# A change to a kernel

A Trainium2 kernel in raw Bass. Each change is traced through the code before it is run; then its result is given, and at the end why.

## The inputs

From the reference program:

~~~python
D_MODEL = 1024
BATCH = 1
SEQ = 512
DEPTH = 1
GRID_W = 64
PLE_DIM = 256
ATT_HEADS = 8
ATT_KV_HEADS = 2
HEAD_DIM = 128
Q_BLOCK = 128
ROPE_THETA = 10000.0
DN_HEADS = 8
DN_DK = 128
DN_DV = 128
CONV_K = 5
CHUNK = 64
EPS = 1e-6
ATT_W = ATT_HEADS * HEAD_DIM
KV_W = ATT_KV_HEADS * HEAD_DIM
DN_KW = DN_HEADS * DN_DK
DN_VW = DN_HEADS * DN_DV
IN_SIZES = (ATT_W, KV_W, KV_W, ATT_W,
            DN_KW, DN_KW, DN_VW, 2 * DN_HEADS, 2 * DN_HEADS, DN_VW,
            D_MODEL, D_MODEL)
IN_W = ATT_W + 2 * KV_W + ATT_W + 2 * DN_KW + DN_VW + 4 * DN_HEADS + DN_VW + 2 * D_MODEL
CTX_LEN = 256
GLA_HEADS = 4
GLA_DK = 64
GLA_DV = 128
GLA_WIDTH = GLA_HEADS * GLA_DV
GATE_RANK = 16
GATE_NORMALIZER = 16.0
POOL_WINDOWS = (2, 4, 8, 16)
POOL_GROUP = 128
POOL_WIDTH = POOL_GROUP * len(POOL_WINDOWS)
MIX_WIDTH = GLA_WIDTH + POOL_WIDTH
Q_COLS = GLA_HEADS * GLA_DK
K_COLS = GLA_HEADS * GLA_DK
V_COLS = GLA_WIDTH
G_COLS = GLA_WIDTH
A_COLS = 2 * GATE_RANK
OFF_K = Q_COLS
def setup_inputs(seed=0):
    out = dict(first_inputs(seed))
    for name, value in second_inputs(seed + 1).items():
        if name != "x":
            out[name + "_2"] = value
    return out
def setup_inputs(seed=0):
    import zlib
    import numpy as np
    out = dict(_drawn_inputs(seed))
    spreads = {}
    factors = {'q_norm': 7.639,
     'k_norm': 8.0,
     'ple_norm': 3.0,
     'norm1_g_2': 3.633,
     'b_decay_2': 3.991,
     'gla_norm_g_2': 23.201,
     'pool_scale_2': 15.747,
     'dn_norm': 5.037,
     'norm_post': 3.817,
     'norm2_g_2': 8.0}
    for name, (base, spread) in spreads.items():
        noise = np.random.default_rng([zlib.crc32(name.encode()), seed]).standard_normal(out[name].shape)
        drawn = base * np.exp(spread * noise) if base else spread * noise
        out[name] = __import__('jax').numpy.asarray(drawn.astype(out[name].dtype))
    for name, factor in factors.items():
        out[name] = (out[name] * factor).astype(out[name].dtype)
    return out
~~~

## The kernel

This version passes the check below. Parts that the changes do not touch are left out, as marked.

~~~python
import itertools
from contextlib import ExitStack
import numpy as np
import concourse.bass as bass
from concourse import mybir
F32 = mybir.dt.float32
U32 = mybir.dt.uint32
ALU = mybir.AluOpType
ACT = mybir.ActivationFunctionType
AXX = mybir.AxisListType.X
P = 128
SEQ, DM = 512, 1024
NT = SEQ // P
KC = DM // P
EPS = 1e-6
HD = 128
# ... lines 17 to 151 left out
def laid_out(inputs):
# ... lines 153 to 157 left out
    wide = [(name, col, n) for _, name, col, n in weight_order()[0] if n != 32]
# ... lines 159 to 166 left out
    kept = set(a) - {name for name, _, _ in wide} - {"p", "norm_pre", "dn_norm", "norm1_g_2", "norm2_g_2",
# ... lines 168 to 171 left out
class Lane:
# ... lines 173 to 181 left out
    def did(self, ins, sem=None, also=()):
        sem = self.chain if sem is None else sem
        ins.then_inc(sem, 1)
# ... lines 185 to 188 left out
    def go(self, ins, sem=None):
        sem = self.chain if sem is None else sem
        ins.then_inc(sem, 1)
# ... lines 192 to 211 left out
        for table, before in ((self.raised, self.at[0]), (self.followed, self.at[1])):
# ... lines 213 to 217 left out
def build(nc, a, out, dumps):
    ctx = ExitStack()
    with ctx:
# ... lines 221 to 478 left out
        READ = (1, 2, 0, 3)
# ... lines 480 to 491 left out
        psv = ctx.enter_context(nc.psum_tensor("psv", [P, 4, 512], F32))
        pss = ctx.enter_context(nc.psum_tensor("pss", [P, 4, 512], F32))
        names = """chain_v chain_s chain_p phase full_v free_v full_s free_s w_used ld_const ld_vecs ld_rope
# ... lines 495 to 529 left out
        slot_of, before, turn_of, last = [], [], [], {}
# ... lines 531 to 541 left out
        at_key = {key: n for n, (key, _, _, _) in enumerate(weights)}
        def slot_view(n):
            _, _, kc, m = weights[n]
# ... lines 545 to 602 left out
        def quarter(v, k, n):
            return v[:, 4 * k:4 * k + 4, n * HALF_T:(n + 1) * HALF_T]
# ... lines 605 to 674 left out
        def _(sp):
# ... lines 676 to 678 left out
            def stream_to(key):
                while True:
                    n = issued[0]
                    k, src, _, _ = weights[n]
                    if before[n] >= 0:
                        sp.wait_ge(s["w_used"], before[n] + 1)
# ... lines 685 to 688 left out
            def load_win(n, x, part=0, parts=1):
                k = n % RING
                c = slice(part * KC // parts, (part + 1) * KC // parts)
# ... lines 692 to 775 left out
            sp.wait_ge(s["w_used"], len(weights))
# ... lines 777 to 796 left out
            load_wout(2, 1)
            rounds = rounds_of(sp)
            with sp.Fori(0, rounds) as r:
                def next_win(n):
                    for part in range(pieces[n]):
                        sp.wait_ge(s["win_used"], r * FREED + (freed_by[n - RING] - pieces[n] + 1 + part))
                        if n == NP - 1:
                            load_win_halves(n)
                        else:
                            for x in range(2):
                                load_win(n, x, part, pieces[n])
                def next_wout(n, used):
                    sp.wait_ge(s["wout_used"], r * NP + used)
                    for x in range(2):
                        if n != RING or (x, 0) not in wout_early:
                            load_wout(n, x)
                next_win(RING)
                for n in range(RING + 1, NP - 2):
                    next_win(n)
                    next_wout(n - 1, n - RING)
                next_wout(NP - 3, NP - 2 - RING)
                next_win(NP - 2)
                next_wout(NP - 2, NP - 1 - RING)
                next_win(NP - 1)
                next_wout(NP - 1, NP - RING)
                with sp.If(r + 1 < rounds):
                    for x, c in wout_early:
                        load_wout_early(x, c)
                    for k in range(RING):
                        used = max(n for n in range(NP) if n % RING == k) + 1
                        sp.wait_ge(s["win_used"], r * FREED + freed_by[used - 1])
                        for part in range(pieces[k]):
                            for x in range(2):
                                load_win(k, x, part, pieces[k])
                        sp.wait_ge(s["wout_used"], r * NP + used)
                        for x in range(2):
                            sp.dma_start(wout[2 * k + x], wout_src[k, x]).then_inc(s["ld_wout", k], 16)
            sp.wait_ge(s["win_used"], last_of(sp) * 4 + 3)
            def x3_again(t):
                sp.dma_start(x3[:, t, :], x3_dram[t * P:(t + 1) * P, :]).then_inc(s["ld_tile", t], 16)
            for t in READ[:2]:
                x3_again(t)
            for k in range(2):
                sp.wait_ge(s[f"st_y{k}"], rounds * (NP // 2 * 16) + 16 * (1 - k))
            for t in READ:
                if t in READ[2:]:
                    x3_again(t)
                for k in range(2):
                    sp.dma_start(ygat[:, k, t, :], y_dram[k * SEQ + t * P:k * SEQ + (t + 1) * P, :])\
                        .then_inc(s["ld_tile", t], 16)
            for n, t in enumerate(END):
                sp.wait_ge(s["out_ready"], n + 1)
                sp.dma_start(out[0, t * P:(t + 1) * P, :], x3[:, t, :]).then_inc(s["ld_out"], 16)
            for name, ap in dumps:
                sp.dma_start(name, ap).then_inc(s["ld_out"], 16)
            sp.wait_ge(s["ld_out"], 16 * (NT + len(dumps)))
        @block.tensor
        def _(pe):
            L = Lane(pe, None)
            jobs = {"v": 0, "s": 0}
            banks = {"v": psv, "s": pss}
            at_slot = [0]
            mm, tr = nc.tensor.matmul, nc.tensor.transpose
            def bank(r):
                n = jobs[r]
                if n >= 4:
                    pe.wait_ge(s["free_" + r], n - 3)
                jobs[r] += 1
                return banks[r][:, n % 4, :]
            def slot(key):
                n = at_slot[0]
                assert weights[n][0] == key, (weights[n][0], key)
# ... lines 869 to 878 stand in the diff
                pe.wait_ge(s["phase"], 4 * n)
# ... lines 880 to 890 stand in the diff
                product(o[:, 0:n], [(w[:, c, j * P:(j + 1) * P], src[:, c, :]) for c in range(kc)])\
                    .then_inc(s["full_" + r], 1)
            def token_tile(r, w, t, src, c0=0, n=WC, kc=KC):
                o = bank(r)
                product(o[:, 0:n], [(src[:, c, t * P:(t + 1) * P], w[:, c, c0:c0 + n]) for c in range(kc)])\
                    .then_inc(s["full_" + r], 1)
            def seven(u, x, part, term, first=False, by_token=False, lower=lambda: None, w=None):
                assert jobs["v"] == SEVEN_JOB[u], (u, jobs["v"])
                if w is None:
                    assert [at_slot[0], at_slot[0] + 1] == seven_slots(u), (u, at_slot[0])
                    w = [slot((SEVEN[u][0], SEVEN[u][1] + j)) for j in range(2)]
                a11, a12, a22 = w[0][:, 0:4, :], w[0][:, 4:8, :], w[1][:, 4:8, :]
                s1, s2, s4 = part
                s3 = w[1][:, 0:4, :]
                by, v = TERM_SET[u][0], 4 * TERM_SET[u][1]
                terms_in = s["term_q_ready"] if by == "q" else s["term_ready"]
                def half(o, l, r, new, sig):
                    if by_token:
                        l, r = r, l
                    for j in range(2):
                        for c in range(4):
# ... lines 912 to 917 stand in the diff
                    lower()
                    half(one_, a12, quarter(x, 1, 0), False, "full_v")
                one_ = bank("v")
                half(one_, a11, quarter(x, 0, 0), True, "mid_ready")
                if first:
                    corner_done()
                two = bank("v")
                pe.wait_ge(s["part_ready"], 4 * u + 2)
                pe.wait_ge(terms_in, v + 2)
                half(two, s2, term[1], True, "mid_ready")
                three = bank("v")
                half(three, s1, term[0], True, "mid_ready")
                if not first:
                    corner_done()
                pe.wait_ge(s["part_ready"], 4 * u + 3)
                pe.wait_ge(terms_in, v + 3)
                pe.wait_ge(s["add_ready"], 2 * u + 1)
# ... lines 935 to 955 stand in the diff
                    turn(r, [v[:, c * P:(c + 1) * P] for c in range(c0, c0 + 4)])
            ada = [0, 0]
            def ada_rows():
                w = [slot(("ada", ada[0] + n)) for n in range(2)]
                o = bank("s")
                for c in range(KC):
# ... lines 962 to 967 stand in the diff
            def ada_turn():
                L.need(s["row_ready"])
                o = bank("s")
                for j in range(2):
                    m = mm(o[:, 4 * j:4 * j + 4], arow[:, ada[1] % 2, j * P:(j + 1) * P], fold_pair, start=True,
                           stop=True)
                m.then_inc(s["full_s"], 1)
                ada[1] += 1
            pe.wait_ge(s["ld_const"], 16)
            o = bank("s")
            for c in range(KC):
                if c % 2 == 0:
                    L.need(s["sq_ready"])
                k = 32 * (c % 4)
                m = mm(o[k:k + 32, :], ones[:, 0:32], xsq[:, c, :], start=(c < 4), stop=(c >= 4))
            m.then_inc(s["full_s"], 1)
            L.need(s["row_ready"])
            o = bank("s")
            for t in range(NT):
                m = mm(o[:, t:t + 1], xsq[:, 0, t * P:(t + 1) * P], fold[:, 0:1], start=True, stop=True)
            m.then_inc(s["full_s"], 1)
            L.need(s["xn_ready"])
            for n in range(2):
                o = bank("v")
                for t in range(2):
                    m = mm(o[:, t * P:(t + 1) * P], ss[:, 2 * n + t:2 * n + t + 1].broadcast_to([P, P]), ident,
                           start=True, stop=True)
                m.then_inc(s["full_v"], 1)
            L.need(s["hT_ready"])
            seven(0, hT, part_q, term_q, True, by_token=True, lower=lambda: L.need(s["hT_ready"]))
            L.need(s["hT_ready"], 2)
            pe.wait_ge(s["ld_const"], 32)
            for u in range(1, 3):
                seven(u, hT, part_q, term_q, by_token=True)
            w = slot("dbda")
            strips(bank("s"), w, hT, SEQ).then_inc(s["full_s"], 1)
            used()
            for t in range(NT):
                if t == 1:
                    L.need(s["dbp_ready"])
                    o = bank("v")
                    for k in range(NT):
                        for x in range(2):
                            m = mm(o[HX[x], k * 32:(k + 1) * 32], dbp[:, chunk(k, x)], fold, start=True, stop=True)
                    m.then_inc(s["full_v"], 1)
                if t % 2 == 0:
                    w = slot(("az", t // 2))
                    feature_tile("s", w, 0, hT)
                    feature_tile("s", w, 1, hT)
                    used()
                ada_rows()
                L.need(s["rope_ready"])
                for h0, n in ((0, 4), (4, 4), (8, 2)):
                    turn("s", [atok[:, t, h * HD:(h + 1) * HD] for h in range(h0, h0 + n)])
                ada_turn()
            L.need(s["qkT_ready"], 12)
            pe.wait_ge(s["raw_ready"], 3 * 3)
            assert jobs["s"] == S_ATT
            for what, i in steps:
                h, t = divmod(i, NT)
                if what == "scores":
                    mm(bank("s"), qkT[:, h, t * P:(t + 1) * P], qkT[:, NH + h // (NH // NKV), :], start=True,
                       stop=True).then_inc(s["full_s"], 1)
                elif what == "turn":
                    L.need(s["probsn_ready"])
                    turn("s", [pb[:, i % 4, k * P:(k + 1) * P] for k in range(NT)])
                elif what == "ada_rows":
                    ada_rows()
                elif what == "ada_turn":
                    ada_turn()
                elif what == "head":
                    L.need(s["pT_ready"], NT)
                    kv = 1280 + (i // (NH // NKV)) * HD
# ... lines 1041 to 1056 left out
            def grow(n):
                pe.wait_ge(s["rhs_ready"], n + 1)
                mm(bank("v"), same, dRG[:, n % 2, :, :].rearrange("p h f -> p (h f)"), start=True, stop=True)\
                    .then_inc(s["full_v"], 1)
            def key_query(n):
# ... lines 1062 to 1067 left out
                m.then_inc(s["full_v"], 1)
            def off_first(n):
# ... lines 1070 to 1073 left out
                for h in range(NH):
                    for x in range(2):
                        ib, jb, jc, _ = off_block(g, x)
# ... lines 1077 to 1079 left out
            def off_second(n):
# ... lines 1081 to 1083 left out
                for h in range(NH):
                    for x in range(2):
                        _, jb, _, _ = off_block(g, x)
# ... lines 1087 to 1108 left out
            def key_values(n, hg):
# ... lines 1110 to 1115 left out
                for x in range(2):
                    m[x].then_inc(s["full_v"], 1)
            def intra(n, hg):
                pe.wait_ge(s["vn_ready"], 2 * n + hg + 1)
                pe.wait_ge(s["at_ready"], n + 1)
                assert jobs["v"] == intra_job(n, hg), (jobs["v"], intra_job(n, hg))
                o = bank("v")
                for h in heads(hg):
                    for x in range(2):
                        m = mm(o[HX[x], (h % 4) * HD:(h % 4 + 1) * HD], dAT[n % 2][HX[x], h, :], dVN[HX[x], h, :],
                               start=True, stop=True)
                m.then_inc(s["full_v"], 1)
            for j in range(24 + 2):
                if j == 2:
                    L.need(s["gg_ready"])
                    o = bank("v")
                    for g in range(2):
                        mm(o[:, g * 32:(g + 1) * 32], tri[g], co_g[:, g * 32:(g + 1) * 32], start=True, stop=True)
                    mm(o[:, 64:128], same, co_g, start=True, stop=True)
                    for x in range(2):
                        m = mm(o[:, 128 + 64 * x:192 + 64 * x], same[:, x * CK:x * CK + 1].broadcast_to([P, P]), co_g,
                               start=True, stop=True)
                    m.then_inc(s["full_v"], 1)
                if j < 24:
                    if j % 2 == 0:
                        w = slot(("dqkv", (j // 2 + 4) % 8 if j < 16 else j // 2))
                    assert jobs["v"] == conv_job(j), (jobs["v"], conv_job(j))
                    feature_tile("v", w, j % 2, hT)
                    if j % 2:
                        used()
                i = j - 2
                if 0 <= i < 16:
                    L.need(s["sq_ready"])
                    o = bank("s")
                    for q in range(NT):
                        for x in range(2):
                            m = mm(o[HX[x], q:q + 1], csq[:, i % 2, chunk(q, x)], ones[:, 0:1], start=True, stop=True)
                    m.then_inc(s["full_s"], 1)
                if 0 <= i < 8 or i >= 16:
                    pe.wait_ge(s["silu_ready"], i + 1)
                    turn_chunks(kT[:, i, :] if i < 8 else cst[:, i % 2, :])
                if j == 23:
                    off_first(0)
                if j == 24:
                    off_second(0)
                if j in KK_AT:
                    pe.wait_ge(s["silu_ready"], NH)
                    for q in KK_AT[j]:
                        o = bank("s")
                        for h in range(NH):
                            for x in range(2):
                                ck = chunk(q, x)
                                m = mm(o[HX[x], h * CK:(h + 1) * CK], kT[:, h, ck], kT[:, h, ck], start=True, stop=True)
                        m.then_inc(s["full_s"], 1)
                if j == 6:
                    grow(0)
                if j == 18:
                    key_query(0)
            leave_stage()
            for n in range(NCK):
                more = n + 1 < NCK
                if n:
                    for hg in range(2):
                        pe.wait_ge(s["st_ready"], 4 * (n - 1) + 2 * hg + 2)
                        with_state("v", kT, n, hg)
                if more:
                    grow(n + 1)
                for hg in range(2):
                    new_values(n, hg)
                if n:
                    for hg in range(2):
                        with_state("s", qT, n, hg)
                if more:
                    for hg in range(2):
# ... lines 1190 to 1195 stand in the diff
                for hg in range(2):
                    intra(n, hg)
                if n < 6:
                    ada_turn()
                if more:
                    off_second(n + 1)
            leave_stage()
            seven(7, hT, part_b, term_z, True)
            seven(8, hT, part_b, term_z)
            for t in range(NT):
                L.need(s["on_ready"])
                for h0 in (0, 4):
                    turn("v", [oacc[:, t, h, :] for h in range(h0, h0 + 4)])
            for u in range(9, 11):
                seven(u, hT, part_b, term_z)
            L.need(s["dz_ready"], KC)
            for u in range(11, 13):
                seven(u, onT, part_b, term_n)
            L.need(s["mixT_ready"], 4)
            seven(13, mixT, part_b, term_w, by_token=True, lower=lambda: L.need(s["mixT_ready"], 4))
            seven(14, mixT, part_b, term_w, by_token=True)
            pe.wait_ge(s["ld_p"], 16)
            w = slot("plep")
            for t in range(NT):
                for c0 in (0, 512):
                    token_tile("s", w, t, pinT, c0, 512, 2)
            used()
            for t in range(NT):
                L.need(s["x1_ready"])
                turn_features(x1[:, t, :])
            L.need(s["x1T_ready"], 2)
            seven(15, x1T, part_b, term_g, True, by_token=True, lower=lambda: L.need(s["half_ready"], 2))
            L.need(s["x1T_ready"], 2)
            L.need(s["half_ready"], 2)
            for t in range(NTC):
                L.need(s["x2_ready"])
                turn_features(ctxt[:, t, :])
            seven(16, x1T, part_b, term_g, by_token=True)
            L.need(s["hc_ready"], NTC)
            L.need(s["half_ready"], NTC)
            wk, wv = slot(("kv2", 0)), slot(("kv2", 1))
            for t in range(NTC):
                token_tile("s", wk, t, hcT)
            for t in range(NTC):
                token_tile("s", wv, t, hcT)
            wv1 = slot(("vp2", 0))
            for t in range(NTC):
                token_tile("s", wv1, t, hcT)
            pe.drain().then_inc(s["phase"], 1)
            for t in range(NT):
                L.need(s["x2_ready"])
                turn_features(xn[:, t, :])
            L.need(s["h2_ready"], 2)
            seven(17, h2T, part_c, term_c, True, by_token=True, lower=lambda: L.need(s["half_ready"], 2), w=[wk, wv])
            L.need(s["h2_ready"], 2)
            L.need(s["half_ready"], 2)
            pe.wait_ge(s["ld_p"], 32)
            for src, n in ((h2T, SEQ), (hcT, CTX)):
                strips(bank("v"), wa2, src, n).then_inc(s["full_v"], 1)
            pe.wait_ge(s["corner_ready"], 14)
            pe.wait_ge(s["raw_ready"], 3 * 17 + 2)
            for j in range(2):
                turn("s", [k2[:, t, j * P:(j + 1) * P] for t in range(NT)])
            seven(18, h2T, part_c, term_c, by_token=True, w=[wv1, slot(("vp2", 1))])
            seven(19, h2T, part_c, term_c)
            seven(20, h2T, part_c, term_c, by_token=True)
            pe.wait_ge(s["corner_ready"], 17)
            pe.wait_ge(s["raw_ready"], 3 * 20 + 2)
            for j in range(2):
                turn("s", [q2tok[:, t, j * P:(j + 1) * P] for t in range(NT)])
            pe.wait_ge(s["ld_small"], 16 * 10)
            L.need(s["a2_ready"], 2)
            for t in range(NT + NTC):
                mm(bank("v"), a2T[:, t * P:(t + 1) * P], wdec, start=True, stop=True).then_inc(s["full_v"], 1)
            pe.wait_ge(s["raw_ready"], 3 * 21)
            for g in range(4 + 1):
                if g < 4:
                    pe.wait_ge(s["ld_pm", g % 2], 16 * (g // 2 + 1))
                    o = bank("v")
                    product(o, [(p2[:, k, g * P:(g + 1) * P], pm[:, g % 2, k, :]) for k in range(NT)])\
                        .then_inc(s["full_v"], 1)
                    pe.drain().then_inc(s["pool_used"], 1)
# ... lines 1278 to 1309 left out
            for n in range(12):
# ... lines 1311 to 1317 left out
                for d in range(2):
# ... lines 1319 to 1326 left out
                    m.then_inc(s["full_v"], 1)
                if n % 2 == 0 and n < 2 * H2:
# ... lines 1329 to 1336 left out
                    for hh in range(2):
                        m[hh].then_inc(s["full_v"], 1)
# ... lines 1339 to 1355 left out
            pe.drain().then_inc(s["gla_used"], 1)
            wo2 = [slot(("wo2", 0)), slot(("wo2", 1))] + wo23
            pe.wait_ge(s["ld_small"], 16 * 12)
            def logits(t):
# ... lines 1360 to 1366 left out
                m.then_inc(s["full_v"], 1)
# ... lines 1368 to 1375 left out
            first = [bank("v") for _ in range(4)]
# ... lines 1377 to 1392 left out
            for b in range(4):
                for c in range(2, 4):
                    m = mm(first[b][:, 0:WC], catT[:, c, 0:P], wo2[b][:, c, :], start=False, stop=(c == 3))
                m.then_inc(s["full_v"], 1)
            for t in range(1, NT):
# ... lines 1398 to 1404 left out
                if t == NT - 1:
                    pe.drain().then_inc(s["phase"], 1)
# ... lines 1407 to 1414 left out
            mm(o[:, NT * NE:(NT + 1) * NE], ones, ahead[:, NT * NE:], start=True, stop=True)\
                .then_inc(s["full_v"], 1)
# ... lines 1417 to 1424 left out
            m.then_inc(s["full_v"], 1)
# ... lines 1426 to 1440 left out
            def turn_xg(o, k, h):
                for c in range(4):
                    m = tr(o[:, c * P:(c + 1) * P], xg[:, k, h * 4 + c::KC], ident)
                m.then_inc(s["full_v"], 1)
# ... lines 1445 to 1462 left out
            def second_half(banks_, k, n, before):
                for c0, o in zip((0, 512), banks_):
# ... lines 1465 to 1470 left out
                    m.then_inc(s["full_v"], 1)
# ... lines 1472 to 1474 left out
            with pe.Fori(0, rounds) as r:
# ... lines 1476 to 1539 left out
                pe.drain().then_inc(s["wout_used"], 1)
# ... lines 1541 to 1557 left out
        def _(act):
# ... lines 1559 to 1587 left out
            def turned(dst, t, gains, shifts):
                b = full()
                for c in range(4, KC):
                    o, src = dst[:, c, t * P:(t + 1) * P], b[:, (c - 4) * P:(c - 3) * P]
                    g = gains[:, c:c + 1]
                    if shifts is None:
                        ins = A(o, src, ACT.Copy, scale=g)
                    else:
                        ins = A(o, src, ACT.Identity, scale=g, bias=shifts[:, c:c + 1])
                    L.did(ins, None, [s["free_s"], s["half_ready"]] if c == KC - 1 else [])
# ... lines 1598 to 1623 left out
            def corner_of(u, dst, func, corner=corner):
                act.wait_ge(s["full_v"], SEVEN_JOB[u] + 1)
                L.did(A(corner(dst, u, 0, 0), seven_bank(u, 0), func), s["corner_ready"])
            def other_of(u, n, dst, func, sig=None, corner=corner):
                j, half = ((1, 1), (0, 1), (1, 0))[n]
                act.wait_ge(s["raw_ready"], 3 * u + n + 1)
                o = corner(dst, u, j, half)
# ... lines 1631 to 1634 left out
            def head_squares(u, j, n, sig):
                for tile in range(2 * n, 2 * n + 2):
                    for h in range(2 * (SEVEN[u][1] + j), 2 * (SEVEN[u][1] + j) + 2):
                        ins = A(jA[:, (2 * (tile % 2) + h % 2) * HD:(2 * (tile % 2) + h % 2 + 1) * HD], atok[:, tile, h * HD:(h + 1) * HD],
                                ACT.Square, accum_out=qk_sum[:, tile, h:h + 1])
                        if h % 2 and tile % 2:
                            L.did(ins, s[sig] if sig else None)
                        else:
                            L.go(ins)
            for u in range(3):
                hold_first(u, held_q)
                if u == 0:
                    act.wait_ge(s["full_v"], SEVEN_JOB[u] + 1)
                    L.did(A(corner_t(atok, u, 0, 0), seven_bank(u, 0), ACT.Copy), s["corner_ready"])
                hold_third(u, held_q)
                if u:
                    act.wait_ge(s["full_v"], SEVEN_JOB[u] + 1)
                    L.did(A(corner_t(atok, u, 0, 0), seven_bank(u, 0), ACT.Copy), s["corner_ready"])
                head_squares(u, 0, 0, None)
                for n, (j, half) in enumerate(((1, 1), (0, 1), (1, 0))):
# ... lines 1655 to 1657 left out
                    head_squares(u, j, half, "atok_ready" if n == 2 else None)
# ... lines 1659 to 1707 left out
            def off_first(n):
                g, _ = step_of(n)
                b = full()
                for x in range(2):
                    _, jb, _, _ = off_block(g, x)
                    L.did(A(dZ[jb, :, :], b[jb, 0:256].rearrange("p (h n) -> p h n", h=NH), ACT.Copy),
                          s["z_ready"] if x else None, [s["free_s"]] if x else [])
            def off_second(n):
                g, _ = step_of(n)
                act.wait_ge(s["tte_ready"], n + 1)
                b = full()
                for x in range(2):
                    _, jb, _, ic = off_block(g, x)
                    L.did(A(dTT[jb, n % 2, :, ic:ic + 32], b[jb, 0:256].rearrange("p (h n) -> p h n", h=NH), ACT.Copy,
                            scale=-1.0), s["tt_ready"] if x else None, [s["free_s"]] if x else [])
            for j in range(24 + 2):
                if j < 24:
                    act.wait_ge(s["full_v"], conv_job(j) + 1)
# ... lines 1726 to 1762 left out
            for n in range(NCK):
                more = n + 1 < NCK
                g, q = step_of(n)
                for hg in range(2):
                    if 0 < n:
                        act.wait_ge(s["st_ready"], 4 * (n - 1) + 2 * hg + 2)
                        act.wait_ge(s["full_v"], intra_job(n - 1, hg) + 1)
# ... lines 1770 to 1772 left out
                if n:
                    for hg in range(2):
# ... lines 1775 to 1777 left out
                        for h in range(hg * 4, hg * 4 + 4):
                            o = dQS[:, h, :] if g else oacc[:, q, h, :]
                            ins = A(o, b[:, (h % 4) * HD:(h % 4 + 1) * HD], ACT.Copy, scale=coef(co_eG, g, q, h))
                            if h % 4 < 3:
                                L.go(ins)
                            else:
                                L.did(ins, s["qs_ready"], [s["free_s"]])
# ... lines 1785 to 1966 left out
            for t in FOLDED:
                act.wait_ge(s["ld_tile", t], 96)
                for k in range(2):
                    ins = A(ygat[:, k, t, :], ygat[:, k, t, :], ACT.Copy, scale=ewt[:, t, k:k + 1])
                    L.did(ins, s["sq_ready"], [s["x3_raw"]])
# ... lines 1972 to 1974 left out
        def _(pool):
# ... lines 1976 to 2024 left out
            def parts(u, part, unused=lambda: None):
# ... lines 2026 to 2033 left out
            def last_part(u, part):
                a12 = slot_view(seven_slots(u)[0])[:, 4:8, :]
                if u:
                    pool.wait_ge(s["full_v"], SEVEN_JOB[u - 1] + 2)
                L.did(TT(part[2], a12, part[1], ALU.subtract), s["part_ready"])
            def terms(x, term, n):
                if n < 3:
                    lo, hi = ((quarter(x, 0, 1), quarter(x, 0, 0)), (quarter(x, 1, 1), term[0]),
                              (quarter(x, 1, 1), quarter(x, 0, 1)))[n]
                else:
                    lo, hi = quarter(x, 1, 0), term[1]
# ... lines 2045 to 2047 left out
            for u in range(3):
                parts(u, part_q)
# ... lines 2050 to 2054 left out
            for u in range(3, 5):
                parts(u, part_a)
# ... lines 2057 to 2060 left out
            for u in range(5, 7):
                parts(u, part_a)
# ... lines 2063 to 2096 left out
            parts(7, part_b)
            phase(3)
            last_part(7, part_b)
            for u in range(8, 10):
                parts(u, part_b)
# ... lines 2102 to 2105 left out
            for u in range(10, 13):
                parts(u, part_b)
# ... lines 2108 to 2110 left out
            parts(13, part_b)
# ... lines 2112 to 2116 left out
            last_part(13, part_b)
            for u in range(14, 16):
                parts(u, part_b)
                last_part(u, part_b)
            pool.wait_ge(s["x1T_ready"], NT)
            terms(x1T, term_g, 0)
            pool.wait_ge(s["half_ready"], NT)
            for n in range(1, 4):
                terms(x1T, term_g, n)
            parts(16, part_b)
            last_part(16, part_b)
            def second_terms():
                phase(4)
                pool.wait_ge(s["term_q_ready"], 4 * TERM_SET[17][1] + 2)
            parts(17, part_c, second_terms)
            last_part(17, part_c)
            nc.gpsimd.memset(wdec, 0.0).then_inc(s["zeroed"], 1)
            for u in range(18, 21):
                parts(u, part_c)
                last_part(u, part_c)
            phase(5)
            pool.sem_inc(s["phase"])
            pool.wait_ge(s["phase"], 4 * 6)
            L.did(nc.gpsimd.memset(xg, 0.0))
            def gather(k, rows_):
                nc.gpsimd.indirect_dma_start(
                    xg[:, k, :], None, xn_dram, bass.IndirectOffsetOnAxis(rows_, 0),
                    bounds_check=SEQ, oob_is_err=False).then_inc(s[f"xg_k{k}"], 16)
            def scatter(k, rows_):
                nc.gpsimd.indirect_dma_start(
                    y_dram, bass.IndirectOffsetOnAxis(ycol[:, k:k + 1], 0), rows_, None,
                    bounds_check=2 * SEQ, oob_is_err=False).then_inc(s[f"st_y{k}"], 16)
            def list_rows(col, k, rows_):
                nc.gpsimd.tensor_copy(col[:, k:k + 1], rows_).then_inc(s["icol_ready"], 1)
                pool.wait_ge(s["icol_ready"], 1)
                pool.sem_inc(s["icol_ready"], -1)
            L.need(s["index_ready"])
            scatter(0, dummy)
            pool.wait_ge(s["st_y0"], 16)
            scatter(1, dummy)
            L.need(s["index_ready"])
            pool.wait_ge(s["rows_saved"], 16 * 2)
            for t in range(NT):
                pool.wait_ge(s["ld_tile", t], 48)
            for k in range(2):
                gather(k, index[:, k:k + 1])
            for k in range(2):
                pool.wait_ge(s["xe_ready"], 2 * k + 2)
                gather(k, index[:, k + 2:k + 3])
            later = slice(NP, ROUNDS * NP)
            pool.wait_ge(s["lexp_ready"], 4)
            L.did(nc.gpsimd.tensor_scalar(row_f[:, later], row_f[:, later], float(NOWHERE), spare, ALU.add, ALU.min))
            L.did(nc.gpsimd.tensor_scalar(row_k[:, later], row_f[:, later], float(SEQ), float(-SEQ), ALU.is_ge, ALU.mult))
            L.did(TT(row_k[:, later], row_k[:, later], row_f[:, later], ALU.add))
            L.did(nc.gpsimd.tensor_copy(y_index[:, later], row_f[:, later]))
            L.did(nc.gpsimd.tensor_copy(index[:, later], row_k[:, later]))
            L.need(s["turns_ready"], 2)
            L.did(TT(last_in, last_in, ewt, ALU.mult))
            L.did(TT(last_wt, pick[:, :, :, NE - 2:NE], last_in.unsqueeze(3).broadcast_to([P, NT, 2, 2]), ALU.mult))
            def per_slot_of(k, x, n):
                return last_wt[:, :, k, x:x + n].unsqueeze(3).broadcast_to([P, NT, n, CAP])
            L.did(TT(mask, rkept[:, :, 0, :].unsqueeze(2).broadcast_to([P, NT, 2, CAP]), per_slot_of(0, 0, 2), ALU.mult))
            for x in range(2):
                part = rkept[:, :, 0, :]
                L.did(TT(part, rkept[:, :, 1, :], per_slot_of(1, x, 1)[:, :, 0, :], ALU.mult))
                L.did(TT(mask[:, :, x, :], mask[:, :, x, :], part, ALU.add), s["table_ready"] if x else None)
            last = last_of(pool)
            def result(i, k):
                nc.gpsimd.tensor_copy(ycol[:, k:k + 1], y_index[:, bass.ds(i * 2 + k, 1)]).then_inc(s["icol_ready"], 1)
                pool.wait_ge(s["yb_ready"], i * 2 + (k + 1))
                pool.wait_ge(s[f"st_y{1 - k}"], i * 16 + (16 + 16 * k))
                pool.wait_ge(s["icol_ready"], 1)
                pool.sem_inc(s["icol_ready"], -1)
                scatter(k, yb[:, k, :])
            with pool.Fori(0, last) as i:
                for k in range(2):
                    pool.wait_ge(s["xe_ready"], i * 4 + (2 * k + 6))
                    list_rows(icol, k, index[:, bass.ds(i * 2 + (k + 4), 1)])
                    gather(k, icol[:, k:k + 1])
                    result(i, k)
            result(last, 0)
            for k in range(2):
                pool.wait_ge(s[f"xg_k{k}"], last * 16 + 32)
                pool.wait_ge(s[f"st_y{k}"], last * 16 + (32 - 16 * k))
        @block.vector
        def _(dve):
            L = Lane(dve, s["chain_v"])
            seen = [0]
            V = nc.vector
            def full():
                L.need(s["full_v"])
                seen[0] += 1
                return psv[:, (seen[0] - 1) % 4, :]
            def phase(n):
                dve.sem_inc(s["phase"])
                dve.wait_ge(s["phase"], 4 * n)
            def squares(v, dst, j):
                L.did(V.tensor_tensor_reduce(j, v, v, 1.0, 0.0, ALU.mult, ALU.add, dst))
            def inv_root(v, n):
                L.did(V.tensor_scalar(v, v, 1.0 / n, EPS, ALU.mult, ALU.add), s["rs_in"])
                L.need(s["rs_out"])
                L.did(V.reciprocal(v, v))
            def mul(o, x, y, *sig):
                L.did(V.tensor_tensor(o, x, y, ALU.mult), *sig)
            def add(o, x, y, *sig):
                L.did(V.tensor_tensor(o, x, y, ALU.add), *sig)
            def scale(o, x, c, *sig):
                L.did(V.tensor_scalar(o, x, c, None, ALU.mult), *sig)
            def turned(dst, t, gains, shifts, sig):
                b = full()
                o = dst[:, 0:4, t * P:(t + 1) * P]
                if shifts is None:
                    mul(o, by4(b), spread(gains[:, 0:4]), None, [s[sig], s["free_v"]])
                else:
                    mul(o, by4(b), spread(gains[:, 0:4]), None, [s["free_v"]])
                    add(o, o, spread(shifts[:, 0:4]), None, [s[sig]])
            dve.wait_ge(s["ld_vecs"], 32)
            for c in range(KC):
                dve.wait_ge(s["ld_tile", c // 2], 16)
                scale(xp[:, c, :], xr[:, c, :], cols[:, V_PRE + c:V_PRE + c + 1])
            L.need(s["rs_out"])
            L.did(V.reciprocal(ss[:, 0:NT], ss[:, 0:NT]), s["xn_ready"])
            for n in range(2):
                b = full()
                for k in range(2):
                    mul(quarter(hT, k, n), quarter(xp, k, n), over(b[:, 0:HALF_T], 4), s["hT_ready"],
                        [s["free_v"]] if k else [])
            def add_second(u, held):
                dve.wait_ge(s["held_ready"], 2 * u + 1)
                dve.wait_ge(s["mid_ready"], 4 * u + 2)
                add(held[2], held[0], seven_bank(u, 1), s["add_ready"])
            def add_seventh(u, held):
                dve.wait_ge(s["mid_ready"], 4 * u + 4)
                add(held[3], held[0], seven_bank(u, 1), s["add_ready"])
            def raw22(u, held, o):
                dve.wait_ge(s["held_ready"], 2 * u + 2)
                add(o, held[3], held[1], s["raw_ready"])
            def raw12(u, held, o):
                L.need(s["full_v"])
                add(o, held[2], seven_bank(u, 2), s["raw_ready"])
            def raw21(u, held, o):
                L.need(s["full_v"])
                add(o, held[0], seven_bank(u, 1), s["raw_ready"])
                seen[0] += 3
                L.raise_(s["free_v"], 3)
            def recombine(u, held, dst, corner=corner):
                add_seventh(u, held)
                raws(u, held, dst, corner)
            def raws(u, held, dst, corner=corner):
                raw22(u, held, corner(dst, u, 1, 1))
                L.need(s["full_v"])
                raw12(u, held, corner(dst, u, 0, 1))
                L.need(s["corner_ready"])
                raw21(u, held, corner(dst, u, 1, 0))
            def term(o, x, y):
                L.did(V.tensor_tensor(o, x, y, ALU.subtract), s["term_q_ready"])
            term(term_q[0], quarter(hT, 0, 1), quarter(hT, 0, 0))
            term(term_q[1], quarter(hT, 1, 1), term_q[0])
            term(term_q[2], quarter(hT, 1, 1), quarter(hT, 0, 1))
            term(term_q[3], quarter(hT, 1, 0), term_q[1])
# ... lines 2277 to 2306 left out
            L.need(s["full_v"])
# ... lines 2308 to 2341 left out
            for u in range(5, 7):
                g, o = [[[corner(v, u, j, n) for n in range(2)] for j in range(2)] for v in (gates, mixT)]
                add_second(u, held_a)
                L.need(s["full_v"])
# ... lines 2346 to 2457 left out
            def right_side(n, hg, b, also):
                g, q = step_of(n)
                dve.wait_ge(s["vb_ready"], 2 * n + hg + 1)
                for h in range(hg * 4, hg * 4 + 4):
                    ins = V.scalar_tensor_tensor(dVB[:, h, :], b[:, (h % 4) * HD:(h % 4 + 1) * HD],
                                                 coef(co_ce, g, q, h), dVB[:, h, :], ALU.mult, ALU.add)
                    if h % 4 < 3:
                        L.go(ins)
                    else:
                        L.did(ins, s["r_ready"], also)
            for n in range(NCK):
# ... lines 2469 to 2484 left out
                if more:
                    for hg in range(2):
                        for x in range(2):
# ... lines 2488 to 2493 left out
                            for h in range(hg * 4, hg * 4 + 4):
                                v = state[:, d, h, :]
                                ins = V.scalar_tensor_tensor(v, v, coef(co[:, 6 + x, :], g, q, h),
                                                             b[:, (h % 4) * HD:(h % 4 + 1) * HD], ALU.mult, ALU.add)
                                if h % 4 < 3:
                                    L.go(ins)
                                else:
                                    L.did(ins, s["st_ready"], [s["free_v"]])
# ... lines 2502 to 2518 left out
                if intra_banks:
                    L.raise_(s["free_v"], 2)
                    term(term_z[0], quarter(hT, 0, 1), quarter(hT, 0, 0))
                    term(term_z[1], quarter(hT, 1, 1), term_z[0])
            phase(3)
            term(term_z[2], quarter(hT, 1, 1), quarter(hT, 0, 1))
            term(term_z[3], quarter(hT, 1, 0), term_z[1])
# ... lines 2526 to 2578 left out
            for u in range(11, 13):
                g, o = [[[corner(v, u, j, n) for n in range(2)] for j in range(2)] for v in (gates, mixT)]
                add_second(u, held_b)
                L.need(s["full_v"])
# ... lines 2583 to 2604 left out
            L.need(s["full_v"])
# ... lines 2606 to 2630 left out
            L.need(s["full_v"])
# ... lines 2632 to 2651 left out
            term(term_c[0], quarter(h2T, 0, 1), quarter(h2T, 0, 0))
            term(term_c[1], quarter(h2T, 1, 1), term_c[0])
            term(term_c[2], quarter(h2T, 1, 1), quarter(h2T, 0, 1))
            term(term_c[3], quarter(h2T, 1, 0), term_c[1])
# ... lines 2656 to 2693 left out
            for n in range(12):
                for d in range(2):
# ... lines 2696 to 2700 left out
                    ins = [V.scalar_tensor_tensor(state_at(d, m2, n + 1), state_at(d, m2, n), dec2[:, d, m2, c:c + 1],
                                                  b[:, m2 * P:(m2 + 1) * P], ALU.mult, ALU.add) for m2 in range(2)]
                    L.go(ins[0])
                    if d:
                        L.did(ins[1], s["free_v"])
                    else:
                        L.go(ins[1], s["free_v"])
# ... lines 2708 to 2765 left out
            gmax, gat, e1, e2, at1, at2, den, _ = [rcol[:, k, :] for k in range(8)]
# ... lines 2767 to 2827 left out
            def to_xe(b, k, h):
                o = xe[:, k, h * 4:h * 4 + 4, :]
                for c in range(4):
                    ins = V.tensor_scalar(o[:, c, :], b[:, c * P:(c + 1) * P], gsp[:, 0, h * 4 + c:h * 4 + c + 1],
                                          gsp[:, 1, h * 4 + c:h * 4 + c + 1], ALU.mult, ALU.add)
                L.did(ins, s["free_v"], [s["xe_ready"]])
# ... lines 2834 to 2837 left out
            def gated(k, job):
                for h in range(2):
                    L.need(s["full_v"])
# ... lines 2841 to 2847 left out
            followed = {s["full_v"]: 4 * NP, s["sil_ready"]: NP}
            rounds = rounds_of(dve)
            with dve.Fori(0, rounds) as r:
# ... lines 2851 to 2855 left out
                def turned_pair(n):
                    for h in range(2):
                        L.need(s["full_v"])
# ... lines 2859 to 2917 left out
~~~

## The check

Each version is built for the chip and then run in the instruction-level simulator with its race detector on. The run must end, and the outputs must be finite and agree with the reference within bounds. A version can fail by a data race, a semaphore race, a deadlock, NaN or inf, wrong values, a read of memory that it has not written, or a refusal by the build. The simulator fills memory that was never written with NaN and refuses most reads of bytes that still belong to an earlier tile.

## Change 1, to the kernel above

~~~diff
--- before.py
+++ after.py
@@ -869,10 +869,18 @@
                 at_slot[0] += 1
                 pe.wait_ge(s["ld_w", slot_of[n]], 16 * turn_of[n])
                 return slot_view(n)
+            unsaid = [0]
             def used(n=1):
-                for _ in range(n):
-                    pe.drain().then_inc(s["w_used"], 1)
+                unsaid[0] += n
+            def say_used(ins):
+                if unsaid[0]:
+                    ins.then_inc(s["w_used"], 1)
+                    unsaid[0] -= 1
+            def say_all_used():
+                while unsaid[0]:
+                    say_used(pe.drain())
             def leave_stage():
+                say_all_used()
                 pe.drain().then_inc(s["phase"], 1)
             def phase(n):
                 leave_stage()
@@ -880,11 +888,15 @@
             def product(o, pairs):
                 for n, (l, r) in enumerate(pairs):
                     m = mm(o, l, r, start=(n == 0), stop=(n == len(pairs) - 1))
+                    if n < len(pairs) - 1:
+                        say_used(m)
                 return m
             def strips(o, l, r, n):
                 for c in range(KC):
                     k = 32 * (c % 4)
                     m = mm(o[k:k + 32, 0:n], l[:, c, :], r[:, c, :], start=(c < 4), stop=(c >= KC - 4))
+                    if c < KC - 1:
+                        say_used(m)
                 return m
             def feature_tile(r, w, j, src, kc=KC, n=SEQ):
                 o = bank(r)
@@ -912,6 +924,8 @@
                             m = mm(o[:, j * HALF_T:(j + 1) * HALF_T], l[:, c, j * P:(j + 1) * P], r[:, c, :],
                                    start=new and j == 0 and c == 0, stop=j == 1 and c == 3,
                                    skip_group_check=True)
+                            if j == 0:
+                                say_used(m)
                     m.then_inc(s[sig], 1)
                 def corner_done():
                     pe.wait_ge(s["held_ready"], 2 * u + 1)
@@ -935,21 +949,25 @@
                 half(two, s3, term[2], False, "mid_ready")
                 pe.wait_ge(s["part_ready"], 4 * u + 4)
                 pe.wait_ge(s["held_ready"], 2 * u + 2)
-                half(three, s4, quarter(x, 1, 1), False, "full_v")
                 pe.wait_ge(terms_in, v + 4)
                 pe.wait_ge(s["add_ready"], 2 * u + 2)
                 half(two, a22, term[3], False, "full_v")
                 used(2)
+                half(three, s4, quarter(x, 1, 1), False, "full_v")
             def turn(r, parts):
                 o = bank(r)
                 for n, v in enumerate(parts):
                     m = tr(o[:, n * P:n * P + v.shape[0]], v, ident[0:v.shape[0], 0:v.shape[0]])
+                    if n < len(parts) - 1:
+                        say_used(m)
                 m.then_inc(s["full_" + r], 1)
             def turn_chunks(v):
                 o = bank("s")
                 for q in range(NT):
                     for x in range(2):
                         m = mm(o[HX[x], q * P:(q + 1) * P], v[:, chunk(q, x)], ident, start=True, stop=True)
+                        if q == 0:
+                            say_used(m)
                 m.then_inc(s["full_s"], 1)
             def turn_features(v):
                 for r, c0 in (("v", 0), ("s", 4)):
@@ -962,6 +980,8 @@
                     for n in range(2):
                         k = 64 * n + 32 * (c % 2)
                         m = mm(o[k:k + 32, 0:WC], csilu[:, c, :], w[n][:, c, :], start=(c < 2), stop=(c >= KC - 2))
+                        if c < 2:
+                            say_used(m)
                 m.then_inc(s["full_s"], 1)
                 used(2)
                 ada[0] += 2
@@ -1190,6 +1210,7 @@
                         key_values(n, hg)
                 if n < 6:
                     ada_rows()
+                    say_all_used()
                 if more:
                     off_first(n + 1)
                     key_query(n + 1)
~~~

### Trace

1. The hunks, in order.
 - `used` now adds to a count `unsaid[0]`. `say_used(ins)` puts one `w_used` increment on a given instruction, `say_all_used` empties the count with drains, and `leave_stage` calls it first.
 - `product` and `strips` offer every matmul but the last to `say_used`.
 - `half` in `seven` offers its four matmuls with `j == 0`.
 - `seven` moves `half(three, s4, quarter(x, 1, 1), False, "full_v")` from before the waits for `terms_in` and `add_ready` to after `half(two, a22, ...)` and `used(2)`. It touches PSUM banks `two` and `three`, the operand `s4`, and the order of two `full_v` increments.
 - `turn`, `turn_chunks` and `ada_rows` offer early matmuls or transposes.
 - `say_all_used()` is added after `ada_rows()` in the `NCK` loop.

2. Could a deferred `w_used` fire before the weight was read? The increment sits on a matmul issued after the last read of that slot. The Trainium skill's TensorE page states that MATMULs start and complete in program order, and its PSUM page that an increment attached to an engine instruction fires on completion. When the carrier completes, the earlier matmuls have completed too, and with them their reads of the weight. In `seven`, `used(2)` follows `half(two, a22, ...)`, the last use of `w[1]`, and `w[0]` is last read before that half; `s4` comes from `part`, not from the slot. In `ada_rows` the carriers come before that call's own `used(2)`, so they only report earlier weights. This closes.

3. Can one instruction carry two increments that clash? `product` leaves out `n == len(pairs) - 1`, `strips` leaves out `c == KC - 1`, `turn` leaves out the last part, and `turn_chunks` uses only `q == 0` of four. In `half` the signalling matmul is `j == 1, c == 3`, while carriers have `j == 0`. In `ada_rows`, carriers have `c < 2` and the final one is `c = 7`. No carrier is also the signaller. The semaphore still has PE as its only visible incrementer, rising by 1.

4. Could postponing increments starve the loader? `stream_to` waits `s["w_used"]` for `before[n] + 1`. After `used(2)` in `seven`, the moved `half(three, ...)` offers four carriers, so both are said inside the same call. After `strips(... "dbda")`, one stays unsaid until the next offered matmul, but `slot(("az", 0))` stands between. Whether its load needs that increment depends on `slot_of` and `before`, whose lines are left out. The end wait `sp.wait_ge(s["w_used"], len(weights))` depends on left-out lines around `wo2` too. These stay open, and both lie after `seven(0)`.

5. Now the moved half. Trace the banks of `seven(u)`: `one_`, `two` and `three` take consecutive jobs, starting at `SEVEN_JOB[u]`. The definition of `seven_bank` is left out, but its index is fixed by use. `add_second` waits `mid_ready` at `4 * u + 2` and reads `seven_bank(u, 1)`. The mid increments come from `one_` (1), `two` with `s2` (2), `three` with `s1` (3) and `two` with `s3` (4), so index 1 is `two`. `corner_of` reads `seven_bank(u, 0)` after one `full_v`, which is `one_`. Index 2 is therefore `three`.

6. Count `full_v` within one call, relative to its start.
 - Before the change: `one_` gives +1 in `corner_done`, `three` with `s4` gives +2, and `two` with `a22` gives +3.
 - After: `one_` gives +1, `two` with `a22` gives +2, and `three` with `s4` gives +3.
 The total is unchanged at three, so no later counter drifts and `assert jobs["v"] == SEVEN_JOB[u]` still holds.

7. Who depends on which of the three? In `raws`, the first `L.need(s["full_v"])` takes +1. `raw12` then does its own `L.need(s["full_v"])`, which is +2, and runs `add(o, held[2], seven_bank(u, 2), s["raw_ready"])`. `raw21` takes +3 and reads `seven_bank(u, 1)`. The DVE order thus matches the old PE order: bank `three` read at +2, bank `two` at +3.

8. Does anything else hold `raw12` back until `three` is final? Its inputs are `held[2]`, made by `add_second`, and the bank. In queue order before it is `raw22`, which waits `held_ready` at `2 * u + 2`; PE also waits that value before either last half, so it adds nothing. `add_seventh` waits `mid_ready` `4 * u + 4`, reached before both last halves. Nothing waits on +3 before `raw12`. With u = 0, +2 fires when the eighth matmul of `half(two, a22, ...)` completes. PE then issues eight accumulating matmuls into `three` with no wait, while DVE is free to read that whole bank. TensorE writes and a VectorE read of one bank overlap unordered; the Trainium skill's PSUM page calls this a bank collision that the hardware does not arbitrate. The same holds at middle calls such as u = 8, and wherever `raws` serves a later call.

9. Second dependant: Pool's `last_part(u, part)` waits `pool.wait_ge(s["full_v"], SEVEN_JOB[u - 1] + 2)` and writes `part[2]`. In `seven`, `s1, s2, s4 = part`, so `part[2]` is `s4`. Formerly +2 meant `half(three, s4, ...)` was over. Now +2 comes before that half, so for u = 8, with `part_b`, the subtraction may overwrite `s4` while PE reads it for call 7. The wait on `full_v` no longer covers the read, so this is a second unordered pair, in SBUF.

10. Is the accumulation itself disturbed? `two` and `three` are different banks, and both last halves pass `new=False`, so exchanging them clears no written-bits. The waits on `held_ready`, `part_ready`, `terms_in` and `add_ready` all still precede their uses. The sums in the banks would be right; only their announcement is exchanged.

11. Weighing. The release bookkeeping is sound in the printed lines, with the loader's depth open. The exchange of halves breaks the meaning of `full_v` at +2 from the first `seven` call on: `raw12` reads the bank still being accumulated, and `last_part` may rewrite `s4` under the reader. The first is met at u = 0 with no order on any schedule, before any possible starvation or final comparison. The forecast is a data race on PSUM bank `three`.

Verdict before the run: it fails with a data race (chance of passing: 3 in 100).

### Result

The version failed with a data race.

~~~text
PsumBankConflict: PSUM bank conflict (core 0): DVE READ(psv) and the earlier PE WRITE(psv) both use PSUM bank 0, partitions 0-31, and nothing orders them: the earlier instruction is PE instruction #72 and engine DVE is only synchronized with PE instructions through #64.
Prior Instruction I-737 :  PE Matmult out=[dt.float32@psv_set+256:[[2048, 128], [1, 256]]] in=[dt.float32@arena_set+38144:[[44100, 128], [1, 256]], dt.float32@arena_set+3968:[[44100, 128], [1, 128]]] start_tensor_calc=False stop_tensor_calc=True tile_size=(128, 128) tile_position=(0, 0)  update:S[full_v]++1
Current Instruction I-10213 : DVE TensorTensor wait:S[full_v]>=4 out=[dt.float32@arena_set+15360:[[44100, 128], [1536, 2], [1, 256]]] in=[dt.float32@arena_set+30720:[[44100, 128], [1, 512]], dt.float32@psv_set:[[2048, 128], [1, 512]]] op=AluOpType.add  update:S[raw_ready]++1
~~~

## Trying a fix

Step 8: at u = 0, `raw12` waits `full_v` >= 4, knows PE through #64, and reads bank 0, `three`, before #72. Restoring the halves' order also cures step 9's `last_part`. Step 4's starvation needs `w[0]` released inside the call and, likely, final releases undeferred.

~~~diff
--- before.py
+++ after.py
@@ -873,4 +873,6 @@
             def used(n=1):
                 unsaid[0] += n
+                if at_slot[0] == len(weights):
+                    say_all_used()
             def say_used(ins):
                 if unsaid[0]:
@@ -950,9 +952,10 @@
                 pe.wait_ge(s["part_ready"], 4 * u + 4)
                 pe.wait_ge(s["held_ready"], 2 * u + 2)
+                half(three, s4, quarter(x, 1, 1), False, "full_v")
                 pe.wait_ge(terms_in, v + 4)
                 pe.wait_ge(s["add_ready"], 2 * u + 2)
+                used()
                 half(two, a22, term[3], False, "full_v")
-                used(2)
-                half(three, s4, quarter(x, 1, 1), False, "full_v")
+                used()
             def turn(r, parts):
                 o = bank(r)
~~~

`three` is again final at +2 and `two` at +3, so `raw12`, `raw21` and `last_part` wait for the right halves. `w[0]` is last read before the `a22` half, whose carriers may therefore release it; `w[1]` stays deferred to a later carrier. Totals of `full_v` and `w_used` are unchanged. Once every slot is taken, `used` drains at once, so the final wait can end. The slot depth in left-out lines remains the main risk. Chance of passing: 85 in 100.

The patched version passed the check.

The patched version passed, which confirms that the restored order cures the fault; it was not run on a chip. No run tested the `used` edits alone. "Step 4's starvation needs" is too strong: step 4 left it open, and no message shows it. That `raw12` reads "before #72" is not what the message says either: it names the write as the earlier access and says that nothing orders the two. Both edits guess at left-out lines, as precautions. Given up are the exchange, the release of `w[1]` inside the call and deferral after the last slot.

## Why change 1 failed

The rule is that a wait for a count covers only what is ordered before the increments that it counts, not what the same engine issues later. It follows from what a semaphore increment on a matmul reports: that matmul and the ones before it. Before the change, the order of the two last halves in `seven` protected both `raw12` and `last_part`.

The result can be wrong on a chip too: the Trainium skill's PSUM page says that a TensorE write and a VectorE read of one bank and quadrant at the same time raise a collision error, and that the read mostly returns wrong data (not run).

The trace in hindsight. The forecast was right. Step 8 decided it, and the message confirms that pair at u = 0. Its call of `raws` there rested on left-out lines; the message says nothing of the later calls that it names, such as u = 8.

Step 4 left the loader's depth and the end wait open. The patched version passes in the simulator, but it stops deferring once every slot is taken. Its pass therefore does not settle whether the deferral as first written would have starved the loader.

Step 9's second race, `last_part` writing `part[2]` against the read of `s4`, follows from the printed wait unless a left-out line of `parts` holds Pool back, and no message reports it. The call of `last_part` for u = 8 lies in left-out lines, while those for u = 14 and 15 are printed. Step 10 is too strong where it says that the sums in the banks would be right: an `s4` overwritten as step 9 describes would spoil the sum in `three`. The patched version does not have it, since the old order of halves is back.

To carry over. When two producers that raise the same counting semaphore are swapped, check for every waiter which buffer its particular count stood for, since the total can stay right while the meaning of each count changes.
